# A change to a kernel

A Trainium2 kernel in raw Bass. Each change is traced through the code before it is run; then its result is given, and at the end why.

## The inputs

From the reference program:

~~~python
D_MODEL = 2048
BATCH = 1
SEQ = 256
DEPTH = 2
N_A = DEPTH // 2
N_B = DEPTH - N_A
EXPAND = 2
D_INNER = EXPAND * D_MODEL
SSM_HEAD_DIM = 64
N_SSM_HEADS = D_INNER // SSM_HEAD_DIM
D_STATE = 128
N_GROUPS = 8
HEADS_PER_GROUP = N_SSM_HEADS // N_GROUPS
CONV_W = 4
CONV_DIM = D_INNER + 2 * N_GROUPS * D_STATE
IN_DIM = D_INNER + CONV_DIM + N_SSM_HEADS
CHUNK = 128
DIFF_HEAD_DIM = 64
N_DIFF_HEADS = D_MODEL // (2 * DIFF_HEAD_DIM)
Q_BLOCK = 128
NUM_BUCKETS = 32
MAX_DISTANCE = 128
D_FF = 4 * D_MODEL
NORM_EPS = 1e-6
kernel_name = "yoco_mamba2_diffattn_block"
~~~

The reference program's inputs, by name, type and shape:

~~~text
x: float32 [1, 256, 2048]
a_in_proj: float32 [1, 2048, 10304]
a_conv_w: float32 [1, 4, 6144]
a_conv_b: float32 [1, 6144]
a_dt_bias: float32 [1, 64]
a_A_log: float32 [1, 64]
a_D: float32 [1, 64]
a_gate_norm_w: float32 [1, 4096]
a_out_proj: float32 [1, 4096, 2048]
kv_norm_w: float32 [2048]
w_k: float32 [2048, 2048]
w_v: float32 [2048, 2048]
rel_bias: float32 [32, 16]
b_w_q: float32 [1, 2048, 2048]
b_lambda_q1: float32 [1, 64]
b_lambda_k1: float32 [1, 64]
b_lambda_q2: float32 [1, 64]
b_lambda_k2: float32 [1, 64]
b_subln_w: float32 [1, 128]
b_out_proj: float32 [1, 2048, 2048]
norm_pre_mix: float32 [2, 2048]
norm_post_mix: float32 [2, 2048]
norm_pre_mlp: float32 [2, 2048]
norm_post_mlp: float32 [2, 2048]
mlp_w1: float32 [2, 2048, 8192]
mlp_w2: float32 [2, 8192, 2048]
~~~

## The kernel

This version passes the check below. Parts that the changes do not touch are left out, as marked.

~~~python
from contextlib import ExitStack
import numpy as np
import concourse.bass as bass
from concourse import mybir
F32 = mybir.dt.float32
F32R = mybir.dt.float32r
I32 = mybir.dt.int32
BF16 = mybir.dt.bfloat16
ALU = mybir.AluOpType
ACT = mybir.ActivationFunctionType
AX = mybir.AxisListType.X
P = 128
D = 2048
S = 256
MT = S // P
DI = 2 * D
G = 8
# ... lines 18 to 26 left out
HEADS = 16
HG = 4
QG = HEADS // HG
DH = 64
FF = 4 * D
BLK = 512
KT = D // P
# ... lines 34 to 41 left out
SMALL_LOADS = 10
RING = 4
UNIT = 512
# ... lines 45 to 52 stand in the diff
CUBIC = 0.375 ** 0.5
def bucket_bounds():
    exact = BUCKETS // 2
# ... lines 56 to 72 left out
        self.raw, self.split = n % RING, n % LEAD
        self.used = number + 1
        self.arrived = 16 * (n // RING + 1)
class Phase:
    def __init__(self, slabs, blocks, before, per_block=1):
        self.slabs, self.blocks, self.per_block, self.next = slabs, blocks, per_block, None
# ... lines 79 to 84 left out
    def slab(self, k, t=0, per=0):
        if per == 0 and k >= self.slabs:
            return self.next.slab(k - self.slabs) if self.next else None
        assert per % LEAD == 0 and per % RING == 0
        n = self.first + k
        slab = Slab(n, n + t * per)
        slab.arrived += t * (16 * per // RING)
        return slab
# ... lines 93 to 102 left out
        self.engine, self.sem, self.base, self.k, self.at = engine, sem, 0, 0, 0
# ... lines 104 to 119 left out
def build(nc, w, out):
    mix = Phase(1 + 20 + 7 * 28 + 8, G, None)
    mlp0 = Phase(8 + 7 * 32 + 24, FF // BLK, mix)
    att = Phase(4 * 24 + 4 * 8, QG, mlp0, per_block=HG)
# ... lines 124 to 130 left out
    MIX_LAST = units(("xs", 8), ("bc", 4), ("z", 8), ("acc", 8))
    ACC = units(("acc", 8))
    MLP_FIRST = units(("up", 8), ("next", 8))
# ... lines 134 to 139 stand in the diff
    ATT_STARTS = tuple(sum(len(order) for order in ATT[:g]) for g in range(QG + 1))
    OUT_BLOCK = {"out0": 0, "out1": 1, "out2": 2}
# ... lines 142 to 146 left out
    OUT_BANKS, MIX_OUT_BANKS, MIX_LAST_BANKS = (3, 5, 3, 5), (3, 5, 0, 5), (0, 3, 5, 0)
# ... lines 148 to 150 left out
    with ctx:
        def sb(name, shape, dt=F32, stack=ctx):
            return stack.enter_context(nc.sbuf_tensor(name, shape, dt))
        rooms = {}
        def halves(name, shape, phase, stack=ctx):
# ... lines 156 to 162 left out
        def sem(name):
            return ctx.enter_context(nc.semaphore(name))
# ... lines 165 to 168 left out
        xhi, xlo = halves("xhl", [P, KT, S], X_PHASE)
        b0 = halves("bhl0", [P, 4, S], B_PHASE[0])
        postw = sb("postw", [P, D])
        junk = sb("junk", [P, 2 * MT, BLK], BF16)
        ident = sb("ident", [P, P])
        ones = sb("ones", [P, P])
        rs_row = sb("rs_row", [P, S])
        par = sb("par", [P, 4 * P])
# ... lines 177 to 185 left out
        ps = ctx.enter_context(nc.psum_tensor("ps", [P, 8, BLK], F32))
# ... lines 187 to 200 left out
        cumb_room = mem.enter_context(nc.sbuf_tensor("cumb", [P, 2 * 4 * S], F32R, align_bytes=UNIT))
        cumb = cumb_room[:, :].bitcast(F32).rearrange("p (r s) -> p r s", r=R)
        last_b = [cumb_room[:, i * 4 * S:(i + 1) * 4 * S].rearrange("p (f s) -> p f s", f=4) for i in range(2)]
# ... lines 204 to 225 left out
        bhi, blo = [b0[0], b1[0]], [b0[1], b1[1]]
# ... lines 227 to 229 left out
        att_b = (b0, b0, features_in(rooms["xhl"], UNIT // 4), features_in(rooms["khl"], 0))
# ... lines 231 to 245 left out
        raw_in = [sem(f"raw_in{i}") for i in range(RING)]
        hi_ready, lo_ready, slab_used = sem("hi_ready"), sem("lo_ready"), sem("slab_used")
        consts_ready, small_in, x_in = sem("consts_ready"), sem("small_in"), sem("x_in")
        heads_in, rel_in, lam_in = sem("heads_in"), sem("rel_in"), sem("lam_in")
# ... lines 250 to 256 stand in the diff
        b_hi, h_ready, u_ready = sem("b_hi"), sem("h_ready"), sem("u_ready")
        xk_hi, xk_lo, rs_spread, rs_row_ready = sem("xk_hi"), sem("xk_lo"), sem("rs_spread"), sem("rs_row_ready")
        dve_chain, act_chain, pool_chain = sem("dve_chain"), sem("act_chain"), sem("pool_chain")
        dt_rows = sem("dt_rows")
        dt_done, dt_v, dt_e, dt_l, da_ready, cum_done, cum_ready = (
            sem("dt_done"), sem("dt_v"), sem("dt_e"), sem("dt_l"), sem("da_ready"), sem("cum_done"), sem("cum_ready"))
        cumt_done, cumt_ready, expd_ready = sem("cumt_done"), sem("cumt_ready"), sem("expd_ready")
# ... lines 264 to 278 left out
        block = ctx.enter_context(nc.Block())
# ... lines 280 to 450 left out
        def _(act):
            chain = Tally(act, act_chain)
            sc = nc.scalar
            def split(s, lo=0):
                act.wait_ge(raw_in[s.raw], s.arrived)
                if above(s.n, LEAD - 1):
                    act.wait_ge(slab_used, s.n - LEAD + 1)
                sc.activation(whi[:, s.split, lo:lo + SLAB], raw[:, s.raw, :], ACT.Copy).then_inc(hi_ready, 1)
            def square_sum(slot, src, dst, done):
                sc.activation(junk[:, slot, 0:src.shape[-1]], src, ACT.Square, accum_out=dst).then_inc(done, 1)
            def square_sums(r, ns):
                for n in ns:
                    t, p = n // PIECES, n % PIECES
# ... lines 464 to 475 stand in the diff
                    x_half(i, TURN_BANKS[i], xhi, col, x_hi)
            def spread_rs(r):
                act.wait_ge(rs_spread, r)
                sc.activation(rs_row[:, :], ps[:, {1: 6, 2: 2, 3: 6}[r], 0:S], ACT.Copy).then_inc(rs_row_ready, 1)
# ... lines 480 to 506 left out
            sc.activation(par[:, :], ps[:, 0, :], ACT.Copy).then_inc(par_ready, 1)
            act.wait_ge(par_ready, 1)
            sc.mul(subw[:, :], par[:, 112:113], 1.0 - LAMBDA_INIT).then_inc(subw_ready, 1)
            for k in range(2):
# ... lines 511 to 517 stand in the diff
            act.wait_ge(dt_v, 1)
            sc.activation(tmp[:, 1, :, :], tmp[:, 0, :, :], ACT.Exp, scale=-1.0)
            sc.activation(hd[:, 1, :], hd[:, 1, :], ACT.Exp).then_inc(dt_e, 1)
            act.wait_ge(dt_l, 1)
            sc.activation(tmp[:, 3, :, :], tmp[:, 2, :, :], ACT.Ln).then_inc(dt_e, 1)
            act.wait_ge(lam_ready, 1)
            sc.activation(neglam[:, 2:4], neglam[:, 0:2], ACT.Exp).then_inc(lam_e, 1)
            def mix_step(first, g, unit, i):
# ... lines 526 to 562 left out
                if (unit, i) == SPREAD[z_first]:
                    act.wait_ge(spread_done, 2 * g + 1)
                    for c in range(MT):
                        last = sc.activation(xs[:, c, :], ps[:, c, :], ACT.Copy)
                    last.then_inc(xs_ready, 1)
                if (unit, i) == STATE[z_first]:
                    act.wait_ge(state_done, g + 1)
                    sc.activation(state[:, :], ps[:, 7, :], ACT.Copy).then_inc(state_ready, 1)
                if (unit, i) == ("z", 7):
                    sc.activation(zs[:, :, :].rearrange("p (b f) s -> p b (f s)", b=2), ps[:, 3:5, :], ACT.Silu).then_inc(zs_ready, 1)
            def steps(ph, first_k, order, body, t=0, per=0, urgent=False):
                for k, (unit, i) in enumerate(order):
                    ahead = ph.slab(first_k + k + LEAD, t, per)
                    if urgent and k == len(order) - 1:
                        body(unit, i)
                        if ahead:
                            split(ahead, shift_ahead(order, k))
                        continue
                    if ahead:
                        split(ahead, shift_ahead(order, k))
                        act.wait_ge(hi_ready, ahead.used)
                    else:
                        act.wait_ge(slab_used, ph.slab(first_k + k).used)
                    body(unit, i)
            steps(mix, 1, MIX_FIRST, lambda u, i: mix_step(True, 0, u, i))
            with act.Fori(0, G - 2) as t:
                steps(mix, 21, MIX_BODY, lambda u, i: mix_step(False, t + 1, u, i), t, 28)
# ... lines 590 to 596 stand in the diff
                        last = sc.activation(bhi[which][:, 2 * n:2 * n + 2, :].rearrange("p f s -> p (f s)"),
# ... lines 598 to 605 stand in the diff
                    if (unit, i) == RS_USED:
                        spread_rs(r)
                        up(0, 0)
                    if (unit, i) == ("next", 7):
                        up(1, 1)
                def step(unit, i, b):
                    if i == 7 and unit in UP_BLOCK:
                        up(UP_BLOCK[unit] % 2, b + UP_BLOCK[unit])
                steps(ph, 0, MLP_FIRST, first_step)
                with act.Fori(0, 7) as t:
                    steps(ph, 16, MLP_BODY, lambda u, i: step(u, i, 2 * t), t, 32)
                steps(ph, 240, MLP_LAST, lambda u, i: output_norm(ph, r, i) if u == "acc1" else None, urgent=True)
            mlp(mlp0, 1, 32)
            def attend(j, p, plan=USUAL_PLAN):
                for i in range(HG):
# ... lines 621 to 629 left out
                    if j == plan.turn_weights[i]:
                        act.wait_ge(at_t, n + 1)
                        sc.activation(att_t[:, :], ps[:, plan.weights_bank, 0:S + P], ACT.Copy).then_inc(at_copied, 1)
# ... lines 633 to 636 left out
                    if j == plan.turn_out[i]:
                        act.wait_ge(ot_done, n + 1)
# ... lines 639 to 649 stand in the diff
                if i == 0 and unit == "k":
                    sc.activation(qt[:, :, :].rearrange("p f s -> p (f s)"), ps[:, 0:2, :].rearrange("p b n -> p (b n)"),
                                  ACT.Copy).then_inc(q_copied, 1)
                if unit in "qk" and not first:
                    attend(i + 8 * (unit == "k"), g - 1)
                if first and unit == "k" and i == 5:
                    spread_rs(2)
                if unit == "v":
                    attend(i - 8, g)
                if i == 7 and unit == "v":
                    for t in range(MT):
                        last = sc.activation(v[:, t, :], ps[:, 5 + t, :], ACT.Copy, scale=rsh[:, t:t + 1])
# ... lines 662 to 668 stand in the diff
            mlp(mlp1, 3, 48)
        @block.vector
        def _(dve):
            chain = Tally(dve, dve_chain)
            ve = nc.vector
            def split(s, lo=0):
                dve.wait_ge(hi_ready, s.n + 1)
                ve.tensor_tensor(out=wlo[:, s.split, lo:lo + SLAB], in0=raw[:, s.raw, :],
                                 in1=whi[:, s.split, lo:lo + SLAB].bitcast(F32),
                                 op=ALU.subtract).then_inc(lo_ready, 1)
# ... lines 679 to 703 left out
            def diagonal(rs, done):
                for t in range(MT):
                    ve.tensor_scalar(diag[:, t, :], ident[:, :], rs[:, t:t + 1], None, ALU.mult).then_inc(done, 1)
            def steps(ph, first_k, order, body, t=0, per=0, urgent=False, early=None):
                for k, (unit, i) in enumerate(order):
                    ahead = ph.slab(first_k + k + LEAD, t, per)
# ... lines 710 to 716 stand in the diff
                        split(ahead, shift_ahead(order, k))
                        dve.wait_ge(lo_ready, ahead.used)
                    else:
                        dve.wait_ge(slab_used, ph.slab(first_k + k).used)
                    body(unit, i)
            def add_output(ph, b, i, banks=OUT_BANKS):
                if i % 2 == 0:
                    return
                nt = i // 2
                cols = y[:, :, nt * BLK:(nt + 1) * BLK]
                bank = banks[nt]
                if ph is mix:
# ... lines 729 to 731 left out
                    last.then_inc(acc_added, 1)
                    return
                ve.tensor_tensor(out=cols, in0=cols, in1=ps[:, bank:bank + 2, :], op=ALU.add).then_inc(acc_added, 1)
            def inverse_rms_of_h(r):
# ... lines 736 to 764 stand in the diff
                                                op0=ALU.mult, op1=ALU.add).then_inc(done, 1)
                        continue
                    ve.tensor_tensor(out=cols, in0=cols, in1=ps[:, 5 + t, :], op=ALU.add).then_inc(done, 1)
# ... lines 768 to 794 stand in the diff
                                                   in1=hi[:, f, :].bitcast(F32), op0=ALU.mult, op1=ALU.subtract)
                last.then_inc(h_ready, 1)
# ... lines 797 to 805 left out
            for k in range(2):
                split(mix.slab(k))
# ... lines 808 to 814 stand in the diff
            dve.wait_ge(heads_in, 48)
            dve.wait_ge(slab_used, mix.slab(0).used)
# ... lines 817 to 854 left out
            def mix_step(first, g, unit, i):
# ... lines 856 to 911 left out
                if (unit, i) == ("z", 7):
# ... lines 913 to 923 left out
                    ve.tensor_tensor(out=yg[:, :, :], in0=yg[:, :, :], in1=zs[:, :, :], op=ALU.mult).then_inc(gated, 1)
            dve.wait_ge(y_zeroed, 1)
            steps(mix, 1, MIX_FIRST, lambda u, i: mix_step(True, 0, u, i))
            with dve.Fori(0, G - 2) as t:
                chain.enter(t, 39)
                steps(mix, 21, MIX_BODY, lambda u, i: mix_step(False, t + 1, u, i), t, 28)
# ... lines 930 to 936 stand in the diff
                    for n in range(2):
                        ve.scalar_tensor_tensor(out=relu[:, n, :].rearrange("p (f s) -> p f s", f=2),
                                                in0=ps[:, UP_BANKS[which][n], :].rearrange("p (f s) -> p f s", f=2), scalar=0.0,
                                                in1=rs_row[:, :].unsqueeze(1).to_broadcast([P, 2, S]),
                                                op0=ALU.max, op1=ALU.mult).then_inc(u_ready, 1)
# ... lines 942 to 944 left out
                    dve.wait_ge(b_hi, ph.features(b))
                    for n in range(2):
                        chain.wait(back=1 - n)
                        last = ve.tensor_tensor(
                            out=blo[which][:, 2 * n:2 * n + 2, :].rearrange("p f s -> p (f s)"), in0=sq[:, n, :],
# ... lines 950 to 957 stand in the diff
                    if (unit, i) == RS_USED:
                        if r == 1:
# ... lines 960 to 964 left out
                def step(unit, i, b):
                    if i == 7 and unit in UP_BLOCK:
                        up(UP_BLOCK[unit] % 2, b + UP_BLOCK[unit])
                    if unit[:3] == "acc":
                        add_output(ph, b + int(unit[3:]), i)
                steps(ph, 0, MLP_FIRST, first_step)
                dve.wait_ge(y_zeroed, r + 1)
                with dve.Fori(0, 7) as t:
# ... lines 973 to 979 stand in the diff
            def attend(j, p, plan=USUAL_PLAN):
                for i in range(HG):
# ... lines 982 to 1011 left out
                    if j == plan.out[i]:
                        dve.wait_ge(o_sq, 2 * n + 2)
                        inverse_rms(rsa, ssa[:, i, :], P, 1e-5)
                        for c in range(MT):
                            ve.tensor_scalar(ob[:, i, c, :], ps[:, plan.out_bank, c * P:(c + 1) * P], rsa[:, c:c + 1], None,
                                             ALU.mult).then_inc(o_ready, 1)
                    if j == plan.turn_out[i]:
                        dve.wait_ge(b_hi, att.ready0 + n + 1)
                        ve.scalar_tensor_tensor(out=att_b[p][1][:, i, :], in0=ps[:, plan.turned_banks[i], 0:S], scalar=subw[:, :],
                                                in1=att_b[p][0][:, i, :].bitcast(F32), op0=ALU.mult, op1=ALU.subtract)\
# ... lines 1022 to 1032 stand in the diff
                    link(ve.tensor_scalar(rs_q[:, :], rsh, DH ** -0.5, None, ALU.mult))
                if unit in "qk" and not first:
                    attend(i + 8 * (unit == "k"), g - 1)
                if (unit, i) == ("k", 7):
                    if first:
                        dve.wait_ge(rs_row_ready, 2)
                    ve.tensor_tensor(out=kt_[:, :, :], in0=ps[:, 3:5, :].rearrange("p b (f s) -> p (b f) s", f=2),
                                     in1=rs_row[:, :].unsqueeze(1).to_broadcast([P, HG, S]), op=ALU.mult).then_inc(k_copied, 1)
                if unit == "v":
                    attend(i - 8, g)
                if unit in OUT_BLOCK:
                    if (unit, i) == ("out0", 0):
                        dve.wait_ge(y_zeroed, 3)
                    add_output(att, OUT_BLOCK[unit], i)
                    if is_last(g):
                        attend(i + 8 * (unit == "out2"), g, LAST_PLAN)
# ... lines 1049 to 1058 stand in the diff
            def three(outs, lhs, rhs, start, stop):
                (lh, ll), (rh, rl) = lhs, rhs
                te.matmul(outs, lh, rh, start=start, stop=False, skip_group_check=True)
                te.matmul(outs, lh, rl, start=False, stop=False, skip_group_check=True)
# ... lines 1063 to 1069 stand in the diff
                    for j in range(tiles):
                        k = i * tiles + j
                        dst = ps[:, banks[f // 2], (f % 2 + half) * S:(f % 2 + half + 1) * S]
# ... lines 1073 to 1080 stand in the diff
                    for j in range(tiles):
                        k = i * tiles + j
                        c = slice(t * P, (t + 1) * P)
                        if cols == BLK:
                            dst, start = ps[:, bank + t, :], k == 0
                        else:
# ... lines 1087 to 1092 stand in the diff
                wh, wl = slot(s, KT)
                for k in range(KT):
                    last = three(ps[0:NH, 7, 0:S], (wh[:, k, :], wl[:, k, :]), (xhi[:, k, :], xlo[:, k, :]),
                                 start=k == 0, stop=k == KT - 1)
                last.then_inc(slab_used, 1)
            def turn_dt():
                pe.wait_ge(dt_rows, 1)
# ... lines 1100 to 1113 stand in the diff
                    for j in range(2):
                        for t in range(MT):
                            k = 2 * i + j
                            last = te.matmul(ps[:, i, j * S + t * P:j * S + (t + 1) * P], h[:, t, k * P:(k + 1) * P],
# ... lines 1118 to 1137 stand in the diff
                    last = te.matmul(ps[:, bank, t * P:(t + 1) * P], ones[:, :], diag[:, t, :], start=True, stop=True,
                                     skip_group_check=True)
                last.then_inc(rs_spread, 1)
# ... lines 1141 to 1222 left out
            def decays():
                pe.wait_ge(da_ready, 1)
                for c in range(MT):
                    te.matmul(ps[:, 7, c * NH:(c + 1) * NH], causal[:, :], da[:, c, :], start=True, stop=True,
                              skip_group_check=True)
                te.matmul(ps[:, 7, 2 * NH:3 * NH], ones[:, :], da[:, 0, :], start=True, stop=True,
                          skip_group_check=True).then_inc(cum_done, 1)
            def sum_squares(g):
                pe.wait_ge(g_added, g)
                for c in range(MT):
                    last = te.matmul(ps[:, 7, c:c + 1], zs[:, 0, c * P:(c + 1) * P], ones[:, 0:1], start=True, stop=True,
                                     skip_group_check=True)
# ... lines 1235 to 1242 left out
            with pe.Fori(0, G - 2) as t:
                for k, (unit, i) in enumerate(MIX_BODY):
                    mix_step(False, t + 1, unit, i, mix.slab(21 + k, t, 28))
            for k, (unit, i) in enumerate(MIX_LAST):
                mix_step(False, G - 1, unit, i, mix.slab(189 + k))
# ... lines 1248 to 1279 stand in the diff
                for i in range(HG):
                    n = HG * p + i
                    if j == plan.logits[i]:
                        if i > 0:
                            pe.wait_ge(lg_ready, n)
                        for c in range(2):
                            cs = slice(c * DH, (c + 1) * DH)
                            te.matmul(ps[:, 2 + 5 * c, 0:S], qt[cs, i, P:], kt_[cs, i, :], start=True, stop=True,
                                      skip_group_check=True)
# ... lines 1289 to 1291 left out
                    if j == plan.out[i]:
# ... lines 1293 to 1295 left out
                        te.matmul(ps[:, plan.out_bank, P:2 * P], att_t[:, 0:P], v[:, 0, i * P:(i + 1) * P], start=True, stop=False,
                                  skip_group_check=True)
                        te.matmul(ps[:, plan.out_bank, P:2 * P], att_t[:, P:2 * P], v[:, 1, i * P:(i + 1) * P], start=False, stop=True,
                                  skip_group_check=True)
                        te.matmul(ps[:, plan.out_bank, 0:P], att_t[:, 2 * P:], v[:, 0, i * P:(i + 1) * P], start=True, stop=True,
                                  skip_group_check=True).then_inc(o_done, 1)
# ... lines 1302 to 1316 left out
            def att_step(first, g, unit, i, s):
                if unit == "q":
                    feature_major(s, i, (0, 1), x)
                if unit == "k":
                    feature_major(s, i, (3, 4), xk)
                if unit == "v":
                    if i == 0 and not first:
                        pe.wait_ge(o_ready, MT * HG * g)
                    token_major(s, i, 8, 5, xk, lo=SHIFT[unit])
                    if i == 1:
                        pe.wait_ge(k_copied, g + 1)
                        if not first:
                            pe.wait_ge(h_ready, att.features(g - 1))
                    attend(i - 8, g)
                if unit in OUT_BLOCK:
                    if i == 2:
                        pe.wait_ge(v_copied, g + 1)
                    output(att, s, i, OUT_BLOCK[unit], att_b[OUT_BLOCK[unit]])
                    if is_last(g):
                        attend(i + 8 * (unit == "out2"), g, LAST_PLAN)
                if unit in "qk" and not first:
                    if (unit, i) == ("q", 0):
                        pe.wait_ge(v_copied, g)
                    if (unit, i) == ("q", 3):
# ... lines 1341 to 1361 stand in the diff
          "kv_norm_w", "w_k", "w_v", "rel_bias", "b_w_q", "b_lambda_q1", "b_lambda_k1", "b_lambda_q2", "b_lambda_k2",
          "b_subln_w", "b_out_proj", "norm_pre_mix", "norm_post_mix", "norm_pre_mlp", "norm_post_mlp",
# ... lines 1364 to 1376 left out
~~~

## The check

Each version is built for the chip and then run in the instruction-level simulator with its race detector on. The run must end, and the outputs must be finite and agree with the reference within bounds. A version can fail by a data race, a semaphore race, a deadlock, NaN or inf, wrong values, a read of memory that it has not written, or a refusal by the build. The simulator fills memory that was never written with NaN and refuses most reads of bytes that still belong to an earlier tile. The race detector takes semaphore waits and drains, with what follows from them, as order. Queue order serves between TensorE's matmuls and transposes, except in the row-tile case below; on another engine it does not order a compute instruction's write after an earlier compute instruction's read, whatever the distance. It also counts as data races, when nothing orders them, two engines on one PSUM bank and 32-partition quadrant, reads included; two matmuls from different row tiles of one tiling mode into one bank and quadrant; and two Pool instructions in which different Q7 cores both read or both write the same 16 partitions, the cores being counted from each operand's start partition. A wait on an engine's compute instruction covers its earlier compute instructions. Most reads of SBUF or PSUM bytes last written under another tensor's name are refused, padding included.

## Change 1, to the kernel above

~~~diff
--- before.py
+++ after.py
@@ -45,8 +45,9 @@
 X_PHASE, KV_PHASE, B_PHASE = 32, 32, (0, 0)
 SLOT = SLAB + UNIT // 4
 SHIFT = {"v": KV_PHASE // 4}
-TURN_BANKS = (3, 4, 5, 6, 2, 7, 3, 4)
-H_PIECES = ((0, 256), (256, 512), (512, 1024), (1024, 1536), (1536, 2048))
+TURN_BANKS = ((3, 7), (4, 4), (5, 5), (6, 6), (2, 2), (7, 7), (3, 3), (4, 4))
+H_PIECES = ((0, 128), (128, 256), (256, 512), (512, 1024), (1024, 1536), (1536, 2048))
+X_PIECE = ((0, 1), (2, 2), (3, 3), (3, 3), (4, 4), (4, 4), (5, 5), (5, 5))
 AWAKE = 40
 H_STEPS = MT * len(H_PIECES)
 SEED_BITS, SEED_SLOPE, SEED_PLUS = 0x5F1FFFF9, 0.703952253, 2.38924456
@@ -134,6 +135,7 @@
     MLP_BODY = units(("acc0", 8), ("up0", 8), ("acc1", 8), ("up1", 8))
     MLP_LAST = units(("acc0", 8), ("acc1", 8))
     UP_BLOCK = {"up": 0, "next": 1, "up0": 2, "up1": 3}
+    XK_TURNS = {2: (0,), 3: (1,), 4: (2, 3), 5: (4, 5), 6: (6, 7)}
     RS_SPREAD, RS_USED = ("next", 0), ("next", 1)
     QKV = (("q", 8), ("k", 8), ("v", 8))
     ATT = (units(*QKV), units(*QKV, ("out0", 8)), units(*QKV), units(*QKV, ("out1", 8), ("out2", 8)))
@@ -250,7 +252,8 @@
         par_t, par_ready = sem("par_t"), sem("par_ready")
         postw_in, cum_out, cumb_in, bias_out, tab_in = (
             sem("postw_in"), sem("cum_out"), sem("cumb_in"), sem("bias_out"), sem("tab_in"))
-        y_zeroed, acc_added, half_added = sem("y_zeroed"), sem("acc_added"), sem("half_added")
+        y_zeroed, acc_added, half_added, half_done = sem("y_zeroed"), sem("acc_added"), sem("half_added"), sem("half_done")
+        xt_first, x_first_hi, x_first_lo = sem("xt_first"), sem("x_first_hi"), sem("x_first_lo")
         y_sq, yw_ready, h_new, h_sq, rms_ready = sem("y_sq"), sem("yw_ready"), sem("h_new"), sem("h_sq"), sem("rms_ready")
         rows_cleared = sem("rows_cleared")
         xt_done, x_hi, x_lo = sem("xt_done"), sem("x_hi"), sem("x_lo")
@@ -464,12 +467,17 @@
                     if n >= 2 * MT:
                         act.wait_ge(h_sq, MT * PIECES * r + n + 1 - 2 * MT)
                     square_sum(n % (2 * MT), h[:, t, piece(p)], ssh[:, t, p:p + 1], h_sq)
-            def x_half(i, bank, dst, col, done):
-                for j in range(2):
-                    k = 2 * i + j
-                    last = sc.activation(dst[:, k, :], ps[:, bank, j * S:(j + 1) * S], ACT.Copy,
-                                         scale=par[:, col + k:col + k + 1])
-                last.then_inc(done, 1)
+            def x_tile(i, j, banks, dst, col):
+                k = 2 * i + j
+                return sc.activation(dst[:, k, :], ps[:, banks[j], j * S:(j + 1) * S], ACT.Copy, scale=par[:, col + k:col + k + 1])
+            def x_half(i, banks, dst, col, done):
+                x_tile(i, 0, banks, dst, col)
+                x_tile(i, 1, banks, dst, col).then_inc(done, 1)
+            def x_first(r, col):
+                act.wait_ge(xt_first, r)
+                x_tile(0, 0, TURN_BANKS[0], xhi, col).then_inc(x_first_hi, 1)
+                act.wait_ge(xt_done, KT // 2 * r + 1)
+                x_tile(0, 1, TURN_BANKS[0], xhi, col).then_inc(x_hi, 1)
             def x_halves(r, tiles, col):
                 for i in tiles:
                     act.wait_ge(xt_done, KT // 2 * r + i + 1)
@@ -511,7 +519,7 @@
                 split(mix.slab(k))
             for i in range(KT // 2):
                 act.wait_ge(xt_done, i + 1)
-                x_half(i, i, xhi, 0, x_hi)
+                x_half(i, (i, i), xhi, 0, x_hi)
             for k in range(2, LEAD):
                 split(mix.slab(k))
             split(mix.slab(LEAD))
@@ -590,7 +598,8 @@
             steps(mix, 189, MIX_LAST, lambda u, i: mix_step(False, G - 1, u, i))
             steps(mix, 217, ACC, lambda u, i: output_norm(mix, 0, i), urgent=True)
             def mlp(ph, r, col):
-                x_halves(r, range(2), col)
+                x_first(r, col)
+                x_halves(r, (1, 2), col)
                 def up(which, b):
                     act.wait_ge(u_ready, 2 * (8 * (r - 1) + b + 1))
                     for n in range(2):
@@ -598,8 +607,8 @@
                                              relu[:, n, :], ACT.Square)
                     last.then_inc(b_hi, 1)
                 def first_step(unit, i):
-                    if unit == "up" and i < 3:
-                        x_halves(r, range(2 * i + 2, 2 * i + 4), col)
+                    if unit == "up" and i < 5:
+                        x_halves(r, (3 + i,), col)
                     if unit == "up" and i in (3, 4):
                         act.wait_ge(h_new, H_STEPS * r)
                         square_sums(r, range(4 * (i - 3), 4 * (i - 2)))
@@ -639,11 +648,11 @@
                         sc.activation(att_b[p][0][:, i, :], ps[:, plan.turned_banks[i], 0:S], ACT.Copy, scale=subw[:, :]).then_inc(b_hi, 1)
             def att_step(first, g, unit, i):
                 if first and unit == "q":
-                    if i < 3:
-                        x_halves(2, range(2 * i + 2, 2 * i + 4), 16)
-                    for j in {0: (0, 1), 3: (2, 3), 4: (4, 5), 5: (6, 7)}.get(i, ()):
+                    for j in XK_TURNS.get(i, ()):
                         act.wait_ge(x_lo, KT + j + 1)
                         x_half(j, TURN_BANKS[j], khi, 64, xk_hi)
+                    if i < 5:
+                        x_halves(2, (3 + i,), 16)
                     if i >= 6:
                         act.wait_ge(h_new, H_STEPS * 2)
                         square_sums(2, range(4 * (i - 6), 4 * (i - 5)))
@@ -662,7 +671,8 @@
                     last.then_inc(v_copied, 1)
                 if unit in OUT_BLOCK and is_last(g):
                     attend(i + 8 * (unit == "out2"), g, LAST_PLAN)
-            x_halves(2, range(2), 16)
+            x_first(2, 16)
+            x_halves(2, (1, 2), 16)
             for g in range(QG):
                 steps(att, ATT_STARTS[g], ATT[g], lambda u, i: att_step(g == 0, g, u, i))
             steps(att, ATT_STARTS[QG], ACC, lambda u, i: output_norm(att, 2, i), urgent=True)
@@ -710,7 +720,6 @@
                     if early:
                         early(unit, i)
                     if urgent and k == len(order) - 1:
-                        dve.wait_ge(slab_used, ph.slab(first_k + k).used)
                         body(unit, i)
                         continue
                     if ahead:
@@ -736,29 +745,36 @@
                 dve.wait_ge(h_sq, MT * PIECES * (r + 1))
                 link(ve.reduce_sum(sum_h, ssh, AX))
                 inverse_rms(rsh, sum_h, D, 1e-6)
-            def x_half(i, bank, hi, lo, col, done):
-                for j in range(2):
-                    k = 2 * i + j
-                    last = ve.scalar_tensor_tensor(
-                        out=lo[:, k, :], in0=ps[:, bank, j * S:(j + 1) * S], scalar=par[:, col + k:col + k + 1],
-                        in1=hi[:, k, :].bitcast(F32), op0=ALU.mult, op1=ALU.subtract)
-                last.then_inc(done, 1)
+            def x_tile(i, j, banks, hi, lo, col):
+                k = 2 * i + j
+                return ve.scalar_tensor_tensor(
+                    out=lo[:, k, :], in0=ps[:, banks[j], j * S:(j + 1) * S], scalar=par[:, col + k:col + k + 1],
+                    in1=hi[:, k, :].bitcast(F32), op0=ALU.mult, op1=ALU.subtract)
+            def x_half(i, banks, hi, lo, col, done):
+                x_tile(i, 0, banks, hi, lo, col)
+                x_tile(i, 1, banks, hi, lo, col).then_inc(done, 1)
             def x_halves(r, tiles, col):
                 for i in tiles:
                     dve.wait_ge(x_hi, KT // 2 * r + i + 1)
                     x_half(i, TURN_BANKS[i], xhi, xlo, col, x_lo)
-            def weigh_y(r, nt):
+            def weigh_y(r, nt, halves=range(MT)):
                 dve.wait_ge(postw_in, 16 * (r + 1))
                 dve.wait_ge(y_sq, MT * (NT * r + nt + 1))
                 cols = slice(nt * BLK, (nt + 1) * BLK)
-                ve.tensor_tensor(out=y[:, :, cols], in0=y[:, :, cols],
-                                 in1=postw[:, cols].unsqueeze(1).to_broadcast([P, MT, BLK]),
-                                 op=ALU.mult).then_inc(yw_ready, 1)
-            def last_output(ph, i):
+                ts = slice(halves[0], halves[-1] + 1)
+                ins = ve.tensor_tensor(out=y[:, ts, cols], in0=y[:, ts, cols],
+                                       in1=postw[:, cols].unsqueeze(1).to_broadcast([P, len(halves), BLK]), op=ALU.mult)
+                if halves[-1] == MT - 1:
+                    ins.then_inc(yw_ready, 1)
+            def last_output(ph, r, i):
                 if i < 7:
                     add_output(ph, ph.blocks - 1, i, MIX_OUT_BANKS if ph is mix else OUT_BANKS)
                     return
                 for t, done in enumerate((half_added, acc_added)):
+                    if t == 0:
+                        dve.wait_ge(half_done, r + 1)
+                    else:
+                        dve.wait_ge(slab_used, ph.slab(ph.slabs - 1).used)
                     cols = y[:, t, (NT - 1) * BLK:]
                     if ph is mix:
                         ve.scalar_tensor_tensor(out=cols, in0=ps[:, 5 + t, :], scalar=rsg[:, t:t + 1], in1=cols,
@@ -768,27 +784,50 @@
             def weigh_early(r, i):
                 if i in (3, 5):
                     weigh_y(r, i // 2 - 1)
-            def residual(r, n):
+            def residual(r, n, halves=range(MT)):
                 lo, hi = H_PIECES[n]
                 dve.wait_ge(yw_ready, NT * r + lo // BLK + 1)
-                for t in range(MT):
+                for t in halves:
                     ve.scalar_tensor_tensor(out=h[:, t, lo:hi], in0=y[:, t, lo:hi], scalar=rsy[:, t:t + 1],
                                             in1=h[:, t, lo:hi], op0=ALU.mult, op1=ALU.add).then_inc(h_new, 1)
-            def boundary(r, slab=None, col=0):
-                weigh_y(r, 2)
+            def post_norm(r):
+                weigh_y(r, 2, (0,))
                 dve.wait_ge(y_sq, MT * NT * (r + 1))
                 link(ve.reduce_sum(sum_y, ssy, AX))
                 inverse_rms(rsy, sum_y, D, 1e-6)
+            def boundary(r, slab, col):
+                post_norm(r)
                 residual(r, 0)
                 residual(r, 1)
-                if slab:
-                    x_halves(r + 1, range(2), col)
+                dve.wait_ge(x_first_hi, r + 1)
+                x_tile(0, 0, TURN_BANKS[0], xhi, xlo, col).then_inc(x_first_lo, 1)
                 residual(r, 2)
-                if slab:
-                    split(slab)
-                residual(r, 3)
+                dve.wait_ge(x_hi, KT // 2 * (r + 1) + 1)
+                x_tile(0, 1, TURN_BANKS[0], xhi, xlo, col).then_inc(x_lo, 1)
+                residual(r, 3, (0,))
+                x_halves(r + 1, (1,), col)
+                residual(r, 3, (1,))
+                split(slab)
+                x_halves(r + 1, (2,), col)
+                weigh_y(r, 2, (1,))
+                residual(r, 4, (0,))
+                x_halves(r + 1, (3,), col)
+                residual(r, 4, (1,))
+            def later_pieces(r, i, col):
+                if i < 4:
+                    x_halves(r + 1, (4 + i,), col)
+                if i == 0:
+                    weigh_y(r, 3)
+                if i == 1:
+                    residual(r, 5)
+            def last_norm(r):
+                post_norm(r)
+                for n in range(4):
+                    residual(r, n)
+                weigh_y(r, 2, (1,))
+                residual(r, 4)
                 weigh_y(r, 3)
-                residual(r, 4)
+                residual(r, 5)
             def block_lo(hi, lo):
                 for f in range(4):
                     last = ve.scalar_tensor_tensor(out=lo[:, f, :], in0=yg[:, f, :], scalar=gpar[:, f:f + 1],
@@ -808,7 +847,7 @@
             dve.wait_ge(par_ready, 1)
             for i in range(KT // 2):
                 dve.wait_ge(x_hi, i + 1)
-                x_half(i, i, xhi, xlo, 0, x_lo)
+                x_half(i, (i, i), xhi, xlo, 0, x_lo)
             for k in range(2, LEAD):
                 split(mix.slab(k))
             split(mix.slab(LEAD))
@@ -930,7 +969,7 @@
             chain.leave(G - 2, 39)
             steps(mix, 189, MIX_LAST, lambda u, i: mix_step(False, G - 1, u, i))
             gate_factor(G)
-            steps(mix, 217, ACC, lambda u, i: last_output(mix, i), urgent=True, early=lambda u, i: weigh_early(0, i))
+            steps(mix, 217, ACC, lambda u, i: last_output(mix, 0, i), urgent=True, early=lambda u, i: weigh_early(0, i))
             boundary(0, mlp0.slab(LEAD - 1), 32)
             def mlp(ph, r, col):
                 def up(which, b):
@@ -950,8 +989,8 @@
                             in1=bhi[which][:, 2 * n:2 * n + 2, :].rearrange("p f s -> p (f s)").bitcast(F32), op=ALU.subtract)
                     last.then_inc(h_ready, 1)
                 def first_step(unit, i):
-                    if unit == "up" and i < 3:
-                        x_halves(r, range(2 * i + 2, 2 * i + 4), col)
+                    if unit == "up":
+                        later_pieces(r - 1, i, col)
                     if (unit, i) == ("up", 5):
                         inverse_rms_of_h(r)
                         diagonal(rsh, rms_ready)
@@ -973,7 +1012,7 @@
                     chain.enter(t, 4)
                     steps(ph, 16, MLP_BODY, lambda u, i: step(u, i, 2 * t), t, 32)
                 chain.leave(7, 4)
-                steps(ph, 240, MLP_LAST, lambda u, i: last_output(ph, i) if u == "acc1" else step(u, i, 14), urgent=True,
+                steps(ph, 240, MLP_LAST, lambda u, i: last_output(ph, r, i) if u == "acc1" else step(u, i, 14), urgent=True,
                       early=lambda u, i: weigh_early(r, i) if u == "acc1" else None)
             mlp(mlp0, 1, 32)
             boundary(1, att.slab(LEAD - 1), 16)
@@ -1022,11 +1061,10 @@
                             .then_inc(h_ready, 1)
             def att_step(first, g, unit, i):
                 if first and unit == "q":
-                    if i < 3:
-                        x_halves(2, range(2 * i + 2, 2 * i + 4), 16)
-                    for j in {0: (0, 1), 3: (2, 3), 4: (4, 5), 5: (6, 7)}.get(i, ()):
+                    for j in XK_TURNS.get(i, ()):
                         dve.wait_ge(xk_hi, j + 1)
                         x_half(j, TURN_BANKS[j], khi, klo, 64, xk_lo)
+                    later_pieces(1, i, 16)
                 if first and (unit, i) == ("k", 1):
                     inverse_rms_of_h(2)
                     diagonal(rsh, rms_ready)
@@ -1049,10 +1087,10 @@
             dve.wait_ge(subw_ready, 1)
             for g in range(QG):
                 steps(att, ATT_STARTS[g], ATT[g], lambda u, i: att_step(g == 0, g, u, i))
-            steps(att, ATT_STARTS[QG], ACC, lambda u, i: last_output(att, i), urgent=True, early=lambda u, i: weigh_early(2, i))
+            steps(att, ATT_STARTS[QG], ACC, lambda u, i: last_output(att, 2, i), urgent=True, early=lambda u, i: weigh_early(2, i))
             boundary(2, mlp1.slab(LEAD - 1), 48)
             mlp(mlp1, 3, 48)
-            boundary(3)
+            last_norm(3)
         @block.tensor
         def _(pe):
             te = nc.tensor
@@ -1063,7 +1101,7 @@
                 return te.matmul(outs, ll, rh, start=False, stop=stop, skip_group_check=True)
             def slot(s, tiles, lo=0):
                 return [t[:, s.split, lo:lo + SLAB].rearrange("p (t n) -> p t n", t=tiles) for t in (whi, wlo)]
-            def feature_major(s, i, banks, x, tiles=2, cols=BLK, half=0, last_i=7):
+            def feature_major(s, i, banks, x, tiles=2, cols=BLK, half=0, last_i=7, between=None):
                 pe.wait_ge(lo_ready, s.n + 1)
                 wh, wl = slot(s, tiles)
                 for f in range(cols // P):
@@ -1073,8 +1111,10 @@
                         c = slice(f * P, (f + 1) * P)
                         last = three(dst, (wh[:, j, c], wl[:, j, c]), (x[0][:, k, :], x[1][:, k, :]),
                                      start=(k == 0 and f % 2 + half == 0), stop=(i == last_i and j == tiles - 1))
+                    if between:
+                        between(f)
                 last.then_inc(slab_used, 1)
-            def token_major(s, i, slabs, bank, x, tiles=2, cols=BLK, lo=0):
+            def token_major(s, i, slabs, bank, x, tiles=2, cols=BLK, lo=0, half=False):
                 pe.wait_ge(lo_ready, s.n + 1)
                 wh, wl = slot(s, tiles, lo)
                 for t in range(MT):
@@ -1087,6 +1127,8 @@
                             dst, start = ps[:, bank, t * cols:(t + 1) * cols], k == 0 and t == 0
                         last = three(dst, (x[0][:, k, c], x[1][:, k, c]), (wh[:, j, :], wl[:, j, :]),
                                      start=start, stop=(i == slabs - 1 and j == tiles - 1))
+                    if half and t == 0:
+                        last.then_inc(half_done, 1)
                 last.then_inc(slab_used, 1)
             def head_major(s):
                 pe.wait_ge(lo_ready, s.n + 1)
@@ -1100,14 +1142,14 @@
                 for c in range(MT):
                     last = te.transpose(ps[:, 7, c * NH:(c + 1) * NH], cumt[:, c * P:(c + 1) * P], ident[0:NH, 0:NH])
                 last.then_inc(dt_done, 1)
-            def output(ph, s, i, b, block, banks=OUT_BANKS):
+            def output(ph, s, i, b, block, banks=OUT_BANKS, half=False):
                 nt = i // 2
                 if i == 0:
                     pe.wait_ge(h_ready, ph.features(b))
                 a = 4 * (ph.block0 + b) + nt
                 if i % 2 == 0 and ph is not mix and (nt >= 2 or ph in (mlp0, mlp1) or is_last(b, ph.blocks) or (ph is att and b == 2)):
                     pe.wait_ge(acc_added, a - 1)
-                token_major(s, i % 2, 2, banks[nt], block)
+                token_major(s, i % 2, 2, banks[nt], block, half=half)
             def transpose_scaled_x():
                 pe.wait_ge(rms_ready, MT)
                 for i in range(KT // 2):
@@ -1118,20 +1160,49 @@
                                              diag[:, t, :], start=True, stop=True, skip_group_check=True)
                     last.then_inc(xt_done, 1)
             def transpose_x(r, i):
-                pe.wait_ge(h_new, H_STEPS * (r - 1) + MT * (1, 2, 3, 3, 4, 4, 5, 5)[i])
-                if i >= 6:
-                    pe.wait_ge(x_lo, KT // 2 * r + i - 5)
+                if i >= 5:
+                    pe.wait_ge(x_lo, KT // 2 * r + max(i - 5, 1))
                     if r == 2:
-                        pe.wait_ge(xk_lo, i - 5)
+                        pe.wait_ge(xk_lo, max(i - 5, 1))
                 for j in range(2):
+                    k = 2 * i + j
+                    pe.wait_ge(h_new, H_STEPS * (r - 1) + MT * (X_PIECE[i][j] + 1))
                     for t in range(MT):
-                        k = 2 * i + j
-                        last = te.transpose(ps[:, TURN_BANKS[i], j * S + t * P:j * S + (t + 1) * P], h[:, t, k * P:(k + 1) * P],
+                        last = te.transpose(ps[:, TURN_BANKS[i][j], j * S + t * P:j * S + (t + 1) * P], h[:, t, k * P:(k + 1) * P],
                                             ident[:, :])
+                    if (i, j) == (0, 0):
+                        last.then_inc(xt_first, 1)
                 last.then_inc(xt_done, 1)
+            def first_slab(r, s):
+                transpose_x(r, 0)
+                pe.wait_ge(lo_ready, s.n + 1)
+                wh, wl = slot(s, 2)
+                outs = [ps[:, f // 2, f % 2 * S:(f % 2 + 1) * S] for f in range(4)]
+                cols = [slice(f * P, (f + 1) * P) for f in range(4)]
+                pe.wait_ge(x_first_hi, r)
+                for f in range(4):
+                    te.matmul(outs[f], wh[:, 0, cols[f]], xhi[:, 0, :], start=f % 2 == 0, stop=False, skip_group_check=True)
+                    te.matmul(outs[f], wl[:, 0, cols[f]], xhi[:, 0, :], start=False, stop=False, skip_group_check=True)
+                transpose_x(r, 1)
+                pe.wait_ge(x_first_lo, r)
+                for f in range(4):
+                    te.matmul(outs[f], wh[:, 0, cols[f]], xlo[:, 0, :], start=False, stop=False, skip_group_check=True)
+                pe.wait_ge(x_lo, KT // 2 * r + 1)
+                for f in range(4):
+                    last = three(outs[f], (wh[:, 1, cols[f]], wl[:, 1, cols[f]]), (xhi[:, 1, :], xlo[:, 1, :]), start=False, stop=False)
+                last.then_inc(slab_used, 1)
+            def x_slab(r, i, s):
+                turn = {1: 0, 5: 1}.get(i)
+                def between(f):
+                    if f == turn:
+                        transpose_x(r, i + 1)
+                if turn is None and i < 7:
+                    transpose_x(r, i + 1)
+                pe.wait_ge(x_lo, KT // 2 * r + i + 1)
+                feature_major(s, i, (0, 1), (xhi, xlo), between=between)
             def keep_awake():
                 for n in range(AWAKE):
-                    te.transpose(ps[:, TURN_BANKS[4], (n % 4) * P:(n % 4 + 1) * P], ident[:, :], ident[:, :])
+                    te.transpose(ps[:, TURN_BANKS[4][0], (n % 4) * P:(n % 4 + 1) * P], ident[:, :], ident[:, :])
             def spread_rs(r, bank):
                 pe.wait_ge(rms_ready, MT * (r + 1))
                 for t in range(MT):
@@ -1248,32 +1319,31 @@
             for k, (unit, i) in enumerate(ACC):
                 if i % 2 == 0:
                     pe.wait_ge(acc_added, 4 * (G - 1) + (2 if i == 6 else i // 2 - 2))
-                output(mix, mix.slab(217 + k), i, G - 1, last_b, MIX_OUT_BANKS)
+                output(mix, mix.slab(217 + k), i, G - 1, last_b, MIX_OUT_BANKS, half=i == 7)
             keep_awake()
             def mlp(ph, r):
                 def up(s, i, b, which):
                     if i == 0 and above(b, 1):
                         pe.wait_ge(b_hi, ph.features(b - 2))
                     feature_major(s, i, UP_BANKS[which], x)
-                def step(unit, i, b, s):
+                def step(unit, i, b, s, half=False):
                     if unit in UP_BLOCK:
                         up(s, i, b + UP_BLOCK[unit], UP_BLOCK[unit] % 2)
                     else:
-                        output(ph, s, i, b + int(unit[3:]), (bhi[int(unit[3:])], blo[int(unit[3:])]))
+                        output(ph, s, i, b + int(unit[3:]), (bhi[int(unit[3:])], blo[int(unit[3:])]), half=half)
+                first_slab(r, ph.slab(0))
                 for k, (unit, i) in enumerate(MLP_FIRST):
-                    if k < 4:
-                        transpose_x(r, 2 * i)
-                        transpose_x(r, 2 * i + 1)
-                    if k < 8:
-                        pe.wait_ge(x_lo, KT // 2 * r + i + 1)
-                    step(unit, i, 0, ph.slab(k))
+                    if 0 < k < 8:
+                        x_slab(r, i, ph.slab(k))
+                    if k >= 8:
+                        step(unit, i, 0, ph.slab(k))
                     if (unit, i) == RS_SPREAD:
                         spread_rs(r, 6)
                 with pe.Fori(0, 7) as t:
                     for k, (unit, i) in enumerate(MLP_BODY):
                         step(unit, i, 2 * t, ph.slab(16 + k, t, 32))
                 for k, (unit, i) in enumerate(MLP_LAST):
-                    step(unit, i, 14, ph.slab(240 + k))
+                    step(unit, i, 14, ph.slab(240 + k), half=(unit, i) == ("acc1", 7))
             mlp(mlp0, 1)
             keep_awake()
             def attend(j, p, plan=USUAL_PLAN):
@@ -1341,21 +1411,21 @@
                         pe.wait_ge(acc_added, NT * (att.block0 + ADDED_BLOCKS[g]))
                     attend(i + 8 * (unit == "k"), g - 1)
             for k, (unit, i) in enumerate(ATT[0]):
-                if k < 4:
-                    transpose_x(2, 2 * i)
-                    transpose_x(2, 2 * i + 1)
-                if k < 8:
-                    pe.wait_ge(x_lo, KT + i + 1)
+                if k == 0:
+                    first_slab(2, att.slab(0))
+                elif k < 8:
+                    x_slab(2, i, att.slab(k))
                 if k == 8:
                     pe.wait_ge(xk_lo, KT // 2)
-                att_step(True, 0, unit, i, att.slab(k))
+                if k >= 8:
+                    att_step(True, 0, unit, i, att.slab(k))
                 if (unit, i) == ("k", 4):
                     spread_rs(2, 2)
             for g in range(1, QG):
                 for k, (unit, i) in enumerate(ATT[g]):
                     att_step(False, g, unit, i, att.slab(ATT_STARTS[g] + k))
             for k, (unit, i) in enumerate(ACC):
-                output(att, att.slab(ATT_STARTS[QG] + k), i, QG - 1, att_b[QG - 1])
+                output(att, att.slab(ATT_STARTS[QG] + k), i, QG - 1, att_b[QG - 1], half=i == 7)
             keep_awake()
             mlp(mlp1, 3)
 INPUTS = ["x", "a_in_proj", "a_conv_w", "a_conv_b", "a_dt_bias", "a_A_log", "a_D", "a_gate_norm_w", "a_out_proj",
~~~

### Trace

1. The hunks in order.
 - Constants: `TURN_BANKS` becomes pairs, with tile 0 split over banks 3 and 7. `H_PIECES` grows to six, so `H_STEPS` is 12. `X_PIECE` is new.
 - `XK_TURNS` is new, `{2: (0,), 3: (1,), 4: (2, 3), 5: (4, 5), 6: (6, 7)}`.
 - New semaphores `half_done`, `xt_first`, `x_first_hi`, `x_first_lo`.
 - Scalar: `x_tile`, `x_first`. `mlp` and the attention entry now take tiles 0, 1, 2 first, then tile 3+i at step i.
 - Vector: `x_tile`, half-wise `weigh_y`, `last_output` by halves, a new `boundary`, `later_pieces`, `last_norm`. `att_step` uses `XK_TURNS`, then `later_pieces`.
 - Tensor: `between` and `half` arguments, `transpose_x` with new waits, `first_slab`, `x_slab`, new loops in `mlp` and `ATT[0]`.

2. Piece numbering. Tile i covers columns 256i to 256i+255. Tile 0's halves are pieces 0 and 1, tile 1 is piece 2 (256–511), tiles 2 and 3 are piece 3, tiles 4 and 5 piece 4, and tiles 6 and 7 piece 5. `X_PIECE` says the same. For r=1, tile 4 waits `h_new` >= 2*(4+1) = 10. `boundary` gives 2+2+2 for pieces 0–2, 2 for piece 3 and 2 for piece 4, which is 10. Piece 5 brings it to 12 in `later_pieces` at i=1. These agree.

3. Does the split of the last output race? `token_major(..., half=True)` increments `half_done` on the last t=0 matmul, in bank 5, while t=1 goes to bank 6. The vector engine waits `half_done` >= r+1 for t=0 and `slab_used` of the last slab for t=1. The calls with `half` are in mix, mlp0, att and mlp1, one each, so the counts are 1, 2, 3, 4 for r = 0 to 3. The engines sit on different banks, so the bank-collision rule is not met.

4. Is half of `weigh_y(r, 2)` read too early? `post_norm` weighs t=0 with no increment. `weigh_y(r, 2, (1,))` increments `yw_ready`, and `residual(r, 4)` waits `NT*r + 3` after it. A wait on the later instruction covers the earlier one, so this closes.

5. Tile 0 at r=1. `x_first` waits `xt_first` >= 1, set after the two transposes into bank 3, and writes `xhi[:, 0]`. `first_slab` waits `x_first_hi`, then `x_first_lo`, then `x_lo` >= 9 before the second half. Tile 0's second half is in bank 7 columns S to 2S. `x_first_lo` comes from the vector engine only after `residual(r, 1)`, and the transposes need only `h_new` 2 and 4. No loop arises here.

6. Step timing, needed for order. In `steps`, the body at k follows `split` of slab k+LEAD. The scalar split waits for `slab_used` of slab k, so body k follows the use of slab k. At r=1, scalar body 0 turns tile 3, which `boundary` awaits; it needs slab 0 used, and `x_lo` 9 was given earlier in `boundary`. Vector body 0 waits tile 4 (scalar body 1, slab 1 used), and `transpose_x(1, 4)` precedes slab 3's matmuls with `h_new` 10. Vector body 1 waits tile 5 (scalar body 2, slab 2 used), and `transpose_x(1, 5)` runs before slab 4 and waits only `x_lo` >= 9. Then `residual(0, 5)` gives 12 for tile 6, turned inside slab 5. The mlp0 entry makes progress.

7. The same walk at r=2, where tiles are also turned into `khi`/`klo` from the same banks. Tile 5 goes to bank 7, which holds half of tile 0, so `transpose_x` has:
 `if i >= 5: pe.wait_ge(x_lo, KT // 2 * r + max(i - 5, 1))` and `if r == 2: pe.wait_ge(xk_lo, max(i - 5, 1))`.
 For i=5 that is `x_lo` >= 17 and `xk_lo` >= 1. Who gives the first `xk_lo`? In vector `att_step`: `for j in XK_TURNS.get(i, ()): dve.wait_ge(xk_hi, j + 1)` and then `x_half(j, ..., xk_lo)`. The table has j=0 under key 2, so the first increment belongs to vector body q2.

8. What stands before body q2 on the vector queue? Body q0: no key, then `later_pieces(1, 0, 16)` waits `x_hi` >= 16+4+1 = 21 for tile 4. That comes from scalar body q1, after `transpose_x(2, 4)` in `x_slab(2, 3, ...)`, which needs no `xk_lo`. Body q1: no key in `XK_TURNS`, then `later_pieces(1, 1, 16)` runs `x_halves(2, (5,), 16)`, whose first line is `dve.wait_ge(x_hi, 8*2 + 5 + 1)`, that is 22.

9. Who makes `x_hi` 22? The semaphore has 8 from the first norm, 8 from r=1 and one per tile at r=2: `x_first` ends with `x_hi` for tile 0, then tiles 1 to 5 give 18 to 22. `x_first_hi` is separate, so it adds nothing. Tile 5 is scalar body q2: first j=0 (`x_lo` >= 17, satisfied, `xk_hi` becomes 1), then `x_halves(2, (5,), 16)` waits `xt_done` >= 22. `xt_done` has 8+8 from earlier and one per tile, so 22 is the end of `transpose_x(2, 5)`.

10. Where does the tensor engine issue it? In `x_slab(2, 4, ...)`: `turn` is None, so `transpose_x(r, i + 1)` runs before slab 4's matmuls and starts by waiting `xk_lo` >= 1. The circle is therefore: vector q1 waits `x_hi` 22; scalar q2 waits `xt_done` 22; tensor waits `xk_lo` 1; `xk_lo` 1 is vector q2, behind q1 in the same in-order queue. The Trainium skill states that the vector queue is strict FIFO, so q2 cannot overtake.

11. Could another increment of `xk_lo` open it? The printed producers are only the eight turns, and `pe.wait_ge(xk_lo, KT // 2)` at k == 8 counts exactly eight. Left-out vector lines 982–1011 are in `attend`, which does not run for "q" when `first`. The old table held `0: (0, 1)`, giving `xk_lo` 2 in body q0 ahead of any tile that needed it; the new table moves this past the tile-5 wait.

12. Weighing. No race was found in the mix and mlp0 paths, and the counts of the new semaphores agree. The attention entry has a closed wait cycle among three engines, independent of timing, reached once mlp0 ends. The forecast is that the run stops there with no engine able to go on.

Verdict before the run: it deadlocks (chance of passing: 4 in 100).

### Result

The version deadlocked.

~~~text
DeadlockException: Deadlock detected!
simulate(): machine quiescent with 12 timeline(s) still parked — deadlock:
  Core 0: DVE waits for ACT, ACT waits for PE, PE waits for DVE.
  The program has branches, so an instruction said to be still to come may never run.
  Core 0: DVE is stuck at I-5081 (TensorScalarPtr, kernel.py:750): x_hi (Sem134) is 21 and must be >= 22. ACT I-2428 (Activation, kernel.py:472) would add 1, but comes 1 instruction after I-2427, where ACT is stuck; 10 more instructions would add to it.
  Core 0: ACT is stuck at I-2427 (Activation, kernel.py:472): xt_done (Sem133) is 21 and must be >= 22. PE I-10703 (Matmult, kernel.py:1171) would add 1, but comes 4 instructions after I-10698, where PE is stuck; 10 more instructions would add to it.
  Core 0: PE is stuck at I-10698 (EventSemaphore, just before kernel.py:1171): xk_lo (Sem140) is 0 and must be >= 1. DVE I-
~~~

## Trying a fix

Step 10 found this circle: DVE at `x_hi` 21 of 22, ACT at `xt_done` 21 of 22, PE at `xk_lo` 0 of 1; the text is cut after that. Key 2 of `XK_TURNS` sets it off. Turn 0 must precede vector q1's tile-5 wait; key 1 does that.

~~~diff
--- before.py
+++ after.py
@@ -136,5 +136,5 @@
     MLP_LAST = units(("acc0", 8), ("acc1", 8))
     UP_BLOCK = {"up": 0, "next": 1, "up0": 2, "up1": 3}
-    XK_TURNS = {2: (0,), 3: (1,), 4: (2, 3), 5: (4, 5), 6: (6, 7)}
+    XK_TURNS = {1: (0,), 3: (1,), 4: (2, 3), 5: (4, 5), 6: (6, 7)}
     RS_SPREAD, RS_USED = ("next", 0), ("next", 1)
     QKV = (("q", 8), ("k", 8), ("v", 8))
~~~

Both queues run turn 0 at q1, before their x tiles. It needs only `x_lo` 17, given in `boundary`, so `xk_lo` 1 frees tile 5 and then `x_hi` 22. Tile 7 needs `xk_lo` 2 from vector q3, whose predecessor q2 waits only for tile 6, turned in slab 5 with `xk_lo` 1 and `h_new` 24. All eight turns remain. The risk is a fault hidden later, in the attention phase, `mlp1`, `last_norm` or left-out waits; a pass is likely. Chance of passing: 86 in 100.

The patched version passed the check.

The run confirms that the one changed key ends the deadlock and shows no further fault; the patched version was not run on a chip. It cures the fault. Turn 0 now stands one step earlier, in q1, ahead of tile 4 on the scalar queue and of tile 5 on the vector queue, and all else of the change stays. "It needs only `x_lo` 17" holds for the scalar turn; the vector turn waits `xk_hi` 1. "Waits only for tile 6" omits the slab waits in `steps`.

## Why change 1 failed

The rule that decides the case is in-order issue: a wait holds back every later increment of its own queue. It is the Trainium skill's strict FIFO for the vector queue, applied to the order in which the code writes the bodies. Before the change the table held `0: (0, 1)`, so vector body q0 gave the first two `xk_lo` ahead of any tile that needed them.

A chip would hang too: the skill's page on debugging hangs names an unsatisfiable set of semaphore waits as a cause.

The trace in hindsight. The forecast was right. Steps 7 to 10 decided it, and the message confirms their cycle. One detail in step 6 is false: "waits only `x_lo` >= 9" leaves out the piece wait; `X_PIECE[5]` is (4, 4), so `transpose_x(1, 5)` also waits `h_new` >= 2*5 = 10, which `boundary` gives. The mlp0 conclusion stands, and the pass of the patched version agrees with it. Step 11 rested partly on left-out lines of `attend`, set aside by its call condition; the message's `xk_lo` fits that.

To carry over. When a change moves a semaphore's increment to a later step of an in-order queue, or makes an earlier tile wait on it, follow the consumers of each tile that waits on it back to that same queue and check that none of them stands ahead of the increment.
